# A change to a kernel

A Trainium2 kernel in Tile. Each change is traced through the code before it is run; then its result is given, and at the end why.

## The inputs

From the reference program:

~~~python
D_MODEL = 1024
BATCH = 1
SEQ = 512
DEPTH = 1
DEC_BATCH = 1
DEC_SEQ = 512
PAST_LEN = 128
N_HEADS = 16
N_KV_HEADS = 4
HEAD_DIM = 64
Q_PER_KV = N_HEADS // N_KV_HEADS
WINDOW = 128
BLOCK = 128
N_BUCKETS = 32
MAX_DISTANCE = 128
ATTN_Q = N_HEADS * HEAD_DIM
ATTN_KV = N_KV_HEADS * HEAD_DIM
NEG_INF = -1e30
SSM_WIDTH = D_MODEL
SSM_GROUP = 16
SSM_GROUPS = SSM_WIDTH // SSM_GROUP
SSM_STATE = 64
N_DIR = 2
DT_MIN = 0.001
DT_MAX = 0.1
D_FF = 4 * D_MODEL
EPS = 1e-6
IN_SPLITS = (ATTN_Q, ATTN_Q + ATTN_KV, ATTN_Q + 2 * ATTN_KV,
             ATTN_Q + 2 * ATTN_KV + SSM_WIDTH,
             ATTN_Q + 2 * ATTN_KV + SSM_WIDTH + D_MODEL)
IN_COLS = ATTN_Q + 2 * ATTN_KV + SSM_WIDTH + 2 * D_MODEL
kernel_name = "hybrid_s5_window_gqa_encoder"
_drawn_inputs = setup_inputs
def setup_inputs(seed: int = 0) -> dict:
    key = jax.random.key(seed)
    ks = jax.random.split(key, 24)
    nrm = jax.random.normal
    f32 = jnp.float32
    G, P, C = SSM_GROUPS, SSM_STATE, SSM_GROUP
    lam_im_base = jnp.broadcast_to(jnp.pi * jnp.arange(P, dtype=f32), (DEPTH, N_DIR, G, P))
    return {
        "x_prompt": nrm(ks[0], (BATCH, SEQ, D_MODEL), f32),
        "x_sample": nrm(ks[1], (DEC_BATCH, DEC_SEQ, D_MODEL), f32),
        "rel_table": 0.2 * nrm(ks[2], (N_BUCKETS, N_HEADS), f32),
        "ln1": 1.0 + 0.02 * nrm(ks[3], (DEPTH, D_MODEL), f32),
        "w_in": nrm(ks[4], (DEPTH, D_MODEL, IN_COLS), f32) * D_MODEL ** -0.5,
        "q_gain": 1.0 + 0.02 * nrm(ks[5], (DEPTH, HEAD_DIM), f32),
        "k_gain": 1.0 + 0.02 * nrm(ks[6], (DEPTH, HEAD_DIM), f32),
        "sink": 0.5 * nrm(ks[7], (DEPTH, N_HEADS), f32),
        "lam_re": -0.5 + 0.01 * nrm(ks[8], (DEPTH, N_DIR, G, P), f32),
        "lam_im": lam_im_base + 0.01 * nrm(ks[9], (DEPTH, N_DIR, G, P), f32),
        "log_dt": jax.random.uniform(ks[10], (DEPTH, N_DIR, G), f32,
                                     math.log(DT_MIN), math.log(DT_MAX)),
        "b_re": nrm(ks[11], (DEPTH, N_DIR, G, P, C), f32) * (2.0 * C) ** -0.5,
        "b_im": nrm(ks[12], (DEPTH, N_DIR, G, P, C), f32) * (2.0 * C) ** -0.5,
        "c_re": nrm(ks[13], (DEPTH, N_DIR, G, C, P), f32) * (2.0 * P) ** -0.5,
        "c_im": nrm(ks[14], (DEPTH, N_DIR, G, C, P), f32) * (2.0 * P) ** -0.5,
        "d_skip": nrm(ks[15], (DEPTH, SSM_WIDTH), f32),
        "w_glu": nrm(ks[16], (DEPTH, D_MODEL, D_MODEL), f32) * D_MODEL ** -0.5,
        "b_glu": 0.01 * nrm(ks[17], (DEPTH, D_MODEL), f32),
        "w_out": nrm(ks[18], (DEPTH, D_MODEL, D_MODEL), f32) * D_MODEL ** -0.5,
        "ln2": 1.0 + 0.02 * nrm(ks[19], (DEPTH, D_MODEL), f32),
        "w_up": nrm(ks[20], (DEPTH, D_MODEL, D_FF), f32) * D_MODEL ** -0.5,
        "w_down": nrm(ks[21], (DEPTH, D_FF, D_MODEL), f32) * D_FF ** -0.5,
    }
def setup_inputs(seed=0):
    import zlib
    import numpy as np
    out = dict(_drawn_inputs(seed))
    spreads = {}
    factors = {'rel_table': 4.861,
     'ln1': 8.0,
     'q_gain': 8.0,
     'k_gain': 8.0,
     'sink': 8.0,
     'lam_re': 64.0,
     'lam_im': 19.862,
     'log_dt': 160.856,
     'b_re': 38.84,
     'b_im': 39.208,
     'c_re': 37.603,
     'c_im': 39.056,
     'b_glu': 64.0,
     'ln2': 8.66}
    for name, (base, spread) in spreads.items():
        noise = np.random.default_rng([zlib.crc32(name.encode()), seed]).standard_normal(out[name].shape)
        drawn = base * np.exp(spread * noise) if base else spread * noise
        out[name] = __import__('jax').numpy.asarray(drawn.astype(out[name].dtype))
    for name, factor in factors.items():
        out[name] = (out[name] * factor).astype(out[name].dtype)
    return out
~~~

## The kernel

This version passes the check below. Parts that the changes do not touch are left out, as marked.

~~~python
import itertools
import math
from contextlib import ExitStack
import numpy as np
import concourse.bass as bass
import concourse.tile as tile
from concourse import mybir
from concourse.masks import make_identity
from concourse._compat import with_exitstack
F32 = mybir.dt.float32
F32R = mybir.dt.float32r
I32 = mybir.dt.int32
# ... lines 13 to 15 left out
P = 128
D = 1024
SEQ = 512
NTOK = 1024
NT = NTOK // P
KT = D // P
NSEQ = 2
HALF = 512
CB = 256
N_HEADS = 16
N_KV = 4
G = 4
HD = 64
BLOCK = 128
NB = SEQ // BLOCK
# ... lines 31 to 34 left out
GROUPS = 64
STATE = 64
CH = 16
T = 8
NCHUNK = SEQ // T
SB = 8
SI = 4
SG = 4
SH = 2
# ... lines 44 to 55 left out
def hybrid_layer(ctx, tc, x, rel, onehot, ln1, w_qkv, w_ug, vectors, lam, coefs, w_glu, w_out, ln2,
                 w_up, w_down, out):
    nc = tc.nc
    V, S, PE, GP, SP = nc.vector, nc.scalar, nc.tensor, nc.gpsimd, nc.sync
    DRAM, PSUM = bass.MemoryType.DRAM, bass.MemoryType.PSUM
    const = ctx.enter_context(tc.tile_pool(name="const", bufs=1))
    small = ctx.enter_context(tc.tile_pool(name="small", bufs=4))
    dram = ctx.enter_context(tc.tile_pool(name="dram", bufs=1, space=DRAM))
    front = ExitStack()
    ps_acc = front.enter_context(tc.tile_pool(name="ps_acc", bufs=3, space=PSUM))
    ps_s = front.enter_context(tc.tile_pool(name="ps_s", bufs=2, space=PSUM))
    ps_t = front.enter_context(tc.tile_pool(name="ps_t", bufs=2, space=PSUM))
    ps_o = front.enter_context(tc.tile_pool(name="ps_o", bufs=1, space=PSUM))
    opers = ExitStack()
    def acc():
        return ps_acc.tile([P, 512], F32, tag="acc", name="acc")
    def tps():
        return ps_t.tile([P, 512], F32, tag="tps", name="tps")
# ... lines 74 to 81 stand in the diff
    ga_scr = dram.tile([KT, P, NTOK], F32, name="ga_scr")
    gs_scr = dram.tile([KT, P, NTOK], F32, name="gs_scr")
    mix_scr = dram.tile([KT, P, NTOK], F32, name="mix_scr")
    x1_scr = dram.tile([NTOK, D], F32, name="x1_scr")
    a_scr = dram.tile([7, P, NPAIR, HALF], F32, name="a_scr")
    rs_scr = dram.tile([NSEQ, N_HEADS, HALF], F32, name="rs_scr")
    line_one = dram.tile([N_HEADS, LINE], F32, name="line_one")
    line_scr = dram.tile([N_HEADS, P, LINE], F32, name="line_scr")
    ident = const.tile([P, P], F32, name="ident")
    make_identity(nc, ident)
    neg_half = const.tile([P, 16], F32, name="neg_half")
# ... lines 93 to 95 left out
    bglu_sb, gain_q, gain_k, nsink = [vec[:, a:b] for a, b in ((0, 8), (8, 9), (9, 10), (10, 26))]
    dd = vec[:, 26:58].rearrange("p (x g) -> p x g", g=2)
    def load_column(src, sub):
        hi = cpool.tile([P, KT, P], F32R, tag="c_hi", name="c_hi")
        lo = cpool.tile([P, KT, P], F32R, tag="c_lo", name="c_lo")
        for i in range(2):
            sl = slice(i * KT // 2, (i + 1) * KT // 2)
            raw = cpool.tile([P, KT // 2, P], F32, tag="c_raw", name="c_raw")
            SP.dma_start(raw, src[:, sl, :])
            S.copy(hi[:, sl, :], raw)
            sub(lo[:, sl, :], raw, hi[:, sl, :].bitcast(F32))
        return hi, lo
    def normed_rows(xt, gain_bc, pool):
        junk = pool.tile([P, D], F32, tag="rn_x", name="rn_junk")
        ss = small.tile([P, 1], F32, tag="ss", name="ss")
        S.activation(junk, xt, AF.Square, scale=D ** -0.5, accum_out=ss)
        rs = small.tile([P, 1], F32, tag="rs", name="rs")
        GP.tensor_scalar_add(ss, ss, EPS)
        GP.tensor_tensor(rs, ss, neg_half[:, 0:1], op=ALU.pow)
        xn = pool.tile([P, D], F32, tag="rn_xn", name="rn_xn")
        V.scalar_tensor_tensor(xn, xt, rs, gain_bc, op0=ALU.mult, op1=ALU.mult)
        return xn
    def turn_rows(xn, kq, dst_hi, dst_lo, col):
        ps = tps()
        for i in range(4):
            kk = kq * 4 + i
            PE.transpose(ps[:, i * P:(i + 1) * P], xn[:, kk * P:(kk + 1) * P], ident)
        psv = ps.rearrange("p (k t) -> p k t", k=4)
        h = dst_hi[:, kq * 4:kq * 4 + 4, col:col + P]
        S.copy(h, psv)
        V.tensor_sub(dst_lo[:, kq * 4:kq * 4 + 4, col:col + P], psv, h.bitcast(F32))
    def mm3(ps, a, b, first, last):
# ... lines 128 to 144 stand in the diff
    cpool = cpool_cm.__enter__()
    evp_cm = tc.tile_pool(name="evp", bufs=2)
    evp = evp_cm.__enter__()
    er = cf.tile([P, 9, GROUPS], F32, name="er")
    ei = cf.tile([P, 9, GROUPS], F32, name="ei")
    br_p = cf.tile([P, GROUPS, T], F32, name="br_p")
    bi_p = cf.tile([P, GROUPS, T], F32, name="bi_p")
    fr = cf.tile([P, GROUPS], F32, name="fr")
    fi = cf.tile([P, GROUPS], F32, name="fi")
    es = cf.tile([P, 9, GROUPS], F32, name="es")
    bs_p = cf.tile([P, GROUPS, T], F32, name="bs_p")
    dmask = vec_pad[:, 64:64 + CH]
    lbt = cf.tile([P, 2, SB, 64], F32, name="lbt")
    columns = [("u", U_BLK + c) for c in range(KT)] + [("a", GA_BLK + c) for c in range(KT)] + [("s", GS_BLK + c) for c in range(KT)]
    loaded, key_tiles, sigmoids = [], [], set()
    phase = {"next": 0, "raw": [], "units": 2 * 3 * KT * NSEQ * len(columns) + 3 * KT * NT, "gelu": False}
    def fetch():
# ... lines 162 to 165 left out
        if i < len(columns):
            shape, src = [P, KT // 2, P], w_ug[columns[i][1]]
# ... lines 168 to 170 left out
        phase["raw"] = [cpool.tile(shape, F32, tag="c_raw", name="c_raw") for _ in range(2)]
        for b, raw in enumerate(phase["raw"]):
            SP.dma_start(raw, src[:, b * shape[1]:(b + 1) * shape[1], :])
    def split(b):
        if not phase["raw"]:
            return
        raw = phase["raw"].pop(0)
        k, n = raw.shape[1:]
        if b == 0:
            loaded.append([cpool.tile([P, 2 * k, n], F32R, tag=tag, name=tag) for tag in ("c_hi", "c_lo")])
        hi, lo = [q[:, b * k:(b + 1) * k, :] for q in loaded[-1]]
# ... lines 182 to 185 left out
    def products(w, s, finish, splits=False):
        ps = acc()
        for n in range(3 * KT):
            k, p = divmod(n, 3)
            wi, hi = [(0, 0), (0, 1), (1, 0)][p]
# ... lines 191 to 198 left out
        dst = evp.tile([P, NTOK], F32, tag="ev", name="up" if kind == "u" else "sg")
# ... lines 200 to 214 left out
    def key_products():
        for t in range(NT):
            if t % 4 == 0:
                key_tiles.append(evp.tile([P, 4, N_KV, HD], F32, tag="ev", name="keys"))
            kt = key_tiles[-1][:, t % 4]
            ps = acc()[:, 0:CB]
            for n in range(3 * KT):
                k, p = divmod(n, 3)
                hi, lo = loaded[len(columns) + k // 4]
# ... lines 224 to 239 left out
    def fillers():
        (one, store_one), (two, store_two) = column(0), column(1)
        yield from one[0]
        for _ in range(8):
# ... lines 244 to 249 left out
        for i in range(2, len(columns)):
            parts, store = column(i)
# ... lines 252 to 264 left out
    order.enter_context(tc.manual_schedule(engines={mybir.EngineType.PE, mybir.EngineType.Pool}))
    with tc.tile_pool(name="xin", bufs=2, reuse_waits="tile") as xin, tc.tile_pool(name="ssmc", bufs=1) as sc:
# ... lines 267 to 299 left out
        ps = ps_o.tile([P, 512], F32, tag="po", name="line")
# ... lines 301 to 331 left out
        S.activation(sh, ang, AF.Sin, scale=0.5)
# ... lines 333 to 341 left out
        for n in (1, 2, 4):
            a, b = slice(1, n + 1), slice(n + 1, 2 * n + 1)
            tr, ti = [t[:, n:n + 1, :].to_broadcast([P, n, GROUPS]) for t in (pr, pi)]
            t1, t2 = tm1[:, 0:n], tm2[:, 0:n]
# ... lines 346 to 374 left out
    with tc.tile_pool(name="hst", bufs=1) as hp:
# ... lines 376 to 384 left out
        with tc.tile_pool(name="ssmt", bufs=2) as sp:
            def tables(c):
# ... lines 387 to 405 left out
                for q in range(SB // SG):
                    g0 = c * SB + q * SG
# ... lines 408 to 470 left out
                V.tensor_mul(dg, dv[:, :, None].to_broadcast([P, SB // 2, CH]),
                             dmask[:, None, :].to_broadcast([P, SB // 2, CH]))
                V.tensor_add(ks[:, :, 8, :], ks[:, :, 8, :], dg)
                lv = lag_scr[:, gs].rearrange("c (q e g) l n -> e c q g l n", e=2, g=SH)
                for e in range(2):
                    kv = ks[e * 64:(e + 1) * 64].rearrange("p (q g) n c -> p q g n c", g=SH)
                    for q in range(SB // SG):
                        GP.dma_start(lv[e, :, q, :, 8:15, :], kv[0:16, q, :, 0:7, :])
                        GP.dma_start(lv[e, :, q, :, 0:7, :], kv[16:32, q, :, 1:8, :])
                        GP.dma_start(lv[e, :, q, :, 7, :], kv[32:48, q, :, 8, :])
            pull(144)
            for c in range(KT):
                tables(c)
        coef_cm.__exit__(None, None, None)
        for t in range(T):
            GP.dma_start(toep_scr[:, t], lag_scr[:, :, 7 - t:15 - t, :].rearrange("c g l n -> c g (l n)"))
        with tc.tile_pool(name="ssmo", bufs=2) as sp:
            def load_batch(g0):
                u_sb = sp.tile([P, SB, NSEQ * NCHUNK], F32, tag="u_sb", name="u_sb")
                GP.dma_start(u_sb, u_scr[g0:g0 + SB].rearrange("g c t k -> (c t) g k"))
                toep = sp.tile([P, SB, T, CH], F32, tag="toep", name="toep")
                GP.dma_start(toep.rearrange("p g t c -> p g (t c)"),
                             toep_scr[:, :, g0:g0 + SB].rearrange("c t g n -> (c t) g n"))
                return u_sb, toep
            def load_table(g0):
                ctab = sp.tile([P, SI, 2, 9 * CH], F32, tag="ctab", name="ctab_in", bufs=3)
                GP.dma_start(ctab.rearrange("p g r n -> p (g r n)"),
                             ct_scr[:, g0:g0 + SI].rearrange("p g r n -> p (g r n)"))
                return ctab
            ahead = [load_batch(0)]
            ahead_c = [load_table(0), load_table(SI), load_table(2 * SI)]
            ahead.append(load_batch(SB))
# ... lines 503 to 510 stand in the diff
                V.tensor_add(h[:, i + 1], t1, t2)
                pull(15)
            phase["gelu"] = True
            pull(32)
            def state_rows(q):
                st = sp.tile([P, 2, SH, NSEQ, NCHUNK], F32, tag="st", name="st", bufs=3)
                hv = h[:, :, :, q * SH:(q + 1) * SH, :].rearrange("p k r g s -> p r (g s) k")
                sv = st.rearrange("p r g s k -> p r (g s) k")
                V.tensor_copy(sv[64:128], hv[64:128, :, :, ::-1])
                if q % 2 == 0:
                    S.copy(sv[0:64], hv[0:64])
# ... lines 522 to 535 stand in the diff
                    o = ps[:, g * P:(g + 1) * P]
                    PE.matmul(o, toep[:, g0 % SB + g].rearrange("p t c -> p (t c)"), u_sb[:, g0 % SB + g, :],
                              start=True, stop=False)
                    for ri in range(2):
                        PE.matmul(o, ctab[:, g0 % SI + g, ri, 0:T * CH],
# ... lines 541 to 557 stand in the diff
        ap.tile([P, 40], F32, name="apart", bufs=1)
        kn = ac.tile([P, NT, N_KV, HD], F32, name="kn")
        va = ac.tile([P, NT, N_KV, P], F32R, name="va")
        def rows_block(w, t, fn):
            ps = acc()
            for k in range(KT):
                hi, lo = w[k // 4]
                mm3(ps[:, 0:CB], [q[:, k, (t % 4) * P:(t % 4 + 1) * P] for q in hT[t // 4]],
                    [hi[:, k % 4, :], lo[:, k % 4, :]], k == 0, k == KT - 1)
            fn(t, ps[:, 0:CB])
        def v_evac(t, ps):
            psv = ps.rearrange("p (h d) -> p h d", h=N_KV)
            S.copy(va[:, t, :, 0:HD], psv)
            V.tensor_sub(va[:, t, :, HD:P], psv, va[:, t, :, 0:HD].bitcast(F32))
        steps = [(j, sq) for j in range(N_KV) for sq in range(NSEQ)]
        weights, keys, queries, biases = {}, {}, {}, {}
        def weight_pieces(j):
            weights[j] = []
            pool = ap if j % 2 == 0 else cpool
            def piece(i):
                if i % 2 == 0:
                    weights[j].append((pool.tile([P, KT // 2, CB], F32R, tag="c_hi", name="w_hi"),
                                       pool.tile([P, KT // 2, CB], F32R, tag="c_lo", name="w_lo")))
                hi, lo = weights[j][-1]
                sl = slice(i % 2 * 2, i % 2 * 2 + 2)
                raw = cpool.tile([P, 2, CB], F32, tag="c_raw", name="w_raw")
                SP.dma_start(raw, w_qkv[Q_BLK + j][:, i * 2:i * 2 + 2, :])
                S.copy(hi[:, sl, :], raw)
                return lambda: V.tensor_sub(lo[:, sl, :], raw, hi[:, sl, :].bitcast(F32))
            return [lambda i=i: piece(i) for i in range(4)]
        def load_biases(j):
            biases[j] = []
            for h in range(G):
                bias = ap.tile([P, 3 * BLOCK], F32, tag="bias", name="bias", bufs=5)
                SP.dma_start(bias, bass.AP(line_scr.tensor, line_scr.offset + (j * G + h) * P * LINE + BLOCK - 1,
                                           [[LINE - 1, P], [1, 3 * BLOCK]]))
                biases[j].append(bias)
        def key_copies(j, sq):
            kd = ap.tile([P, 4, 2, HD], F32, tag="qn", name="kd")
            GP.tensor_copy(kd, kn[:, sq * 4:sq * 4 + 4, j, None, :].to_broadcast([P, 4, 2, HD]))
            return kd
        def key_turn(j, sq, kd):
            kh = ap.tile([P, HALF], F32R, tag="kh", name="kh")
            kl = ap.tile([P, HALF], F32R, tag="kl", name="kl")
            keys[j, sq] = (kh, kl)
            ps = tps()
            for t in range(4):
                PE.transpose(ps[:, t * P:(t + 1) * P], kd[:, t].rearrange("p a d -> p (a d)"), ident)
            S.activation(kh, ps, AF.Copy, scale=gain_k)
            V.scalar_tensor_tensor(kl, ps, gain_k, kh.bitcast(F32), op0=ALU.mult, op1=ALU.subtract)
# ... lines 608 to 614 stand in the diff
                for i in range(self.k, min(self.k + n, 3 * KT)):
                    k, p = divmod(i, 3)
                    hi, lo = weights[j][k // 4]
                    act, w = [(0, hi), (0, lo), (1, hi)][p]
                    PE.matmul(self.ps, hT[sq][act][:, k, col:col + P], w[:, k % 4, :], start=i == 0, stop=i == 3 * KT - 1)
                self.k += n
            def square(self):
                self.psv = self.ps.rearrange("p (h d) -> p h d", h=G)
                self.sq = ap.tile([P, G, HD], F32, tag="sq", name="sq", bufs=1)
                S.activation(self.sq, self.psv, AF.Square, scale=HD ** -0.5)
            def power(self):
                ms = small.tile([P, G], F32, tag="ms", name="ms")
                V.reduce_sum(ms, self.sq, axis=AX.X)
                self.rq = small.tile([P, G], F32, tag="rq", name="rq")
                GP.tensor_scalar_add(ms, ms, EPS)
                GP.tensor_tensor(self.rq, ms, neg_half[:, 0:G], op=ALU.pow)
            def norm(self):
# ... lines 632 to 638 stand in the diff
                self.ptv = self.pt[0:64].rearrange("p (h t) -> p h t", h=G)
                self.dst = queries[self.key][:, :, self.t * P:(self.t + 1) * P]
                S.activation(self.dst[0:64], self.ptv, AF.Copy, scale=gain_q[0:64])
            def low(self):
                V.scalar_tensor_tensor(self.dst[64:128], self.ptv, gain_q[0:64], self.dst[0:64].bitcast(F32),
                                       op0=ALU.mult, op1=ALU.subtract)
        class Unit:
            def __init__(self, j, sq, qb, sums, ya):
                self.j, self.sq, self.qb, self.sums, self.ya = j, sq, qb, sums, ya
                self.k0, self.k1 = max(qb - 1, 0), min(qb + 2, NB)
                self.nkb, self.nk = self.k1 - self.k0, (self.k1 - self.k0) * P
                self.tails = []
                self.p = ap.tile([P, G, 1 + 3 * BLOCK], F32, tag="p", name="p", bufs=3)
                GP.tensor_copy(self.p[:, :, 0], nsink[:, j * G:(j + 1) * G])
                self.nmx = small.tile([P, G], F32, tag="nmx", name="nmx")
                self.s, self.pt, self.hl = {}, {}, {}
            def scores(self, h):
                ps = self.s[h] = sps()
                qs = queries[self.j, self.sq][:, h, self.qb * P:(self.qb + 1) * P]
                for i, kk in enumerate(keys[self.j, self.sq]):
                    PE.matmul(ps[:, 0:self.nk], qs, kk[:, self.k0 * P:self.k1 * P], start=i == 0, stop=i == 1)
            def largest(self, h):
                hh, b0 = self.j * G + h, (self.k0 - self.qb + 1) * P
                V.tensor_tensor_reduce(self.p[:, h, 1:1 + self.nk], self.s[h][:, 0:self.nk],
                                       biases[self.j][h][:, b0:b0 + self.nk], -1.0,
                                       nsink[:, hh:hh + 1], ALU.add, ALU.min, self.nmx[:, h:h + 1])
            def exp(self, h):
                p = self.p[:, h, 0:1 + self.nk]
                S.activation(p, p, AF.Exp, bias=self.nmx[:, h:h + 1], scale=-1.0,
                             accum_out=self.sums[:, h, self.qb:self.qb + 1])
            def turn(self, i):
                pt = self.pt[i] = tps()
                for h in range(G):
                    PE.transpose(pt[:, h * P:(h + 1) * P], self.p[:, h, 1 + i * P:1 + (i + 1) * P], ident)
            def high(self, i):
                ph = ap.tile([P, 512], F32R, tag="ph", name="ph")
                S.copy(ph, self.pt[i])
                self.hl[i] = [ph]
            def low(self, i):
                pl = ap.tile([P, 512], F32R, tag="pl", name="pl")
                V.tensor_sub(pl, self.pt[i], self.hl[i][0].bitcast(F32))
                self.hl[i].append(pl)
            def value(self, i, part):
                if i == 0 and part == 0:
                    self.po = ps_o.tile([P, 512], F32, tag="po", name="po")
                vv = va[:, self.sq * 4 + self.k0 + i, self.j, :]
                PE.matmul(self.po, vv, self.hl[i][part], start=i + part == 0, stop=i == self.nkb - 1 and part == 1)
            def lower_part(self):
                self.ol = ap.tile([64, G, P], F32, tag="ol", name="ol", bufs=1)
                S.copy(self.ol, self.po[64:128].rearrange("p (h t) -> p h t", h=G))
            def add(self):
                pov = self.po[0:64].rearrange("p (m e t) -> p m e t", m=2, e=2)
                olv = self.ol.rearrange("p (m e) t -> p m e t", m=2)
                for e in range(2):
                    V.tensor_add(self.ya[e * 64:(e + 1) * 64, :, self.qb * P:(self.qb + 1) * P], pov[:, :, e], olv[:, :, e])
        class Divide:
            def __init__(self, j, sq, sums, ya, last=False):
                self.j, self.sq, self.sums, self.ya, self.last = j, sq, sums, ya, last
                self.queue = GP if last else SP
            def invert(self):
                self.rs = small.tile([P, G * NB], F32, tag="rsum", name="rsum", bufs=2)
                V.reciprocal(self.rs, self.sums.rearrange("p h b -> p (h b)"))
            def turn(self):
                j, sq = self.j, self.sq
                pt = tps()
                PE.transpose(pt[0:G * NB, 0:P], self.rs, ident)
                row = ap.tile([G * NB, P], F32, tag="row", name="row", bufs=1)
                S.copy(row, pt[0:G * NB, 0:P])
                self.queue.dma_start(rs_scr[sq, j * G:(j + 1) * G, :].rearrange("h (b t) -> (h b) t", b=NB), row)
                self.fac = (ap.tile([P, 2, HALF], F32, tag="ya", name="fac") if self.last
                            else evp.tile([P, 2, HALF], F32, tag="ev", name="fac"))
                for e in range(2):
                    src = rs_scr[sq, j * G + e, :]
                    self.queue.dma_start(self.fac[e * 64:(e + 1) * 64],
                                         bass.AP(rs_scr.tensor, src.offset, [[0, 64], [2 * HALF, 2], [1, HALF]]))
            def multiply(self):
                j, sq = self.j, self.sq
# ... lines 716 to 721 stand in the diff
                hi, lo = [pool.tile([P, KT // 2, CB], F32R, tag=t, name=n) for t, n in (("c_hi", "w_hi"), ("c_lo", "w_lo"))]
                raw = ap.tile([P, KT // 2, CB], F32, tag=tag, name="w_in", bufs=bufs)
                SP.dma_start(raw, src[:, e * 4:e * 4 + 4, :])
                for sl in (slice(0, 2), slice(2, 4)):
                    S.copy(hi[:, sl, :], raw[:, sl, :])
                    V.tensor_sub(lo[:, sl, :], raw[:, sl, :], hi[:, sl, :].bitcast(F32))
                halves.append((hi, lo))
            return halves
        for sq in range(NSEQ):
            SP.dma_start(kn[:, sq * 4:sq * 4 + 4], key_tiles[sq])
        w_q = whole_block(w_qkv[Q_BLK], ap, "ya", 2)
        weights[0] = w_q
        w_v = whole_block(w_qkv[V_BLK], cpool, "p", 3)
        load_biases(0)
        kd = key_copies(0, 0)
        rows = None
        for t in range(4):
            new = Tile(0, 0, t)
            new.project(3 * KT)
            new.square()
            new.power()
            new.norm()
            if rows:
                rows.turn()
                rows.high()
                rows.low()
            rows = new
            rows_block(w_v, t, v_evac)
            if t == 0:
# ... lines 751 to 766 stand in the diff
                nxt = steps[i + 1] if i + 1 < len(steps) else None
                sums = small.tile([P, G, NB], F32, tag="sm", name="sm", bufs=2)
# ... lines 769 to 783 stand in the diff
                    cur.largest(0)
                    if qb == 3 and late:
                        late.multiply()
                    cur.scores(1)
                    if owed:
                        owed.add()
                    cur.largest(1)
                    if n3:
                        prev.turn(0)
                        prev.high(0)
                    project(6)
                    if n3:
                        prev.low(0)
                    cur.exp(0)
                    cur.exp(1)
                    if rows and not rows.qn:
                        rows.norm()
                    if qb == 0 and nxt:
                        kd = key_copies(*nxt)
                    if div:
                        div.invert()
                    cur.scores(2)
                    cur.largest(2)
                    if n3:
                        prev.turn(1)
                        prev.high(1)
                    project(4)
                    if n3:
                        prev.value(0, 0)
                    project(2)
                    cur.exp(2)
                    cur.scores(3)
                    if lower:
                        lower()
                        lower = None
# ... lines 819 to 824 left out
                    if n3 > 2:
                        prev.turn(2)
                    if kd:
                        key_turn(*nxt, kd)
                    if div:
                        div.turn()
                    project(4)
                    if rows:
                        rows.high()
                        rows.low()
                    if n3 > 2:
                        prev.high(2)
                    if n3:
                        prev.value(1, 0)
                    cur.exp(3)
                    if n3 > 2:
                        prev.low(2)
                    project(4)
                    if n3:
                        prev.value(1, 1)
                    project(4)
                    if n3 > 2:
                        prev.value(2, 0)
                        prev.value(2, 1)
                    if new:
                        new.square()
                    if n3:
                        prev.lower_part()
                    if extra:
                        lower = extra.pop(0)()
                    if qb == 1:
                        late = div
                    owed, prev, rows = prev, cur, new
# ... lines 858 to 890 stand in the diff
    wpool_cm = tc.tile_pool(name="wpool", bufs=1, side="right", reuse_waits="tile")
    wpool = wpool_cm.__enter__()
    def row_piece(w, half, k, raw):
        SP.dma_start(raw, w_out[half, :, k])
        S.copy(w[0][:, k], raw)
        V.tensor_sub(w[1][:, k], raw, w[0][:, k].bitcast(F32))
    w_rows = [slot(wpool), None]
# ... lines 898 to 904 stand in the diff
                for t_, scr in zip(ab_, (mix_scr, ga_scr, gs_scr)):
                    GP.dma_start(t_, scr[m, :, s * HALF:(s + 1) * HALF])
                at, ga, gs_ = ab_
                for gate, blk in ((ga, GA_BLK), (gs_, GS_BLK)):
# ... lines 909 to 920 stand in the diff
                V.tensor_sub(mt[1][:, m, :], gl, mt[0][:, m, :].bitcast(F32))
            row_piece(w_rows[0], 0, m, cpool.tile([P, HALF], F32, tag="c_raw", name="w_raw"))
    cpool_cm.__exit__(None, None, None)
    t4p_cm = tc.tile_pool(name="t4p", bufs=1, reuse_waits="tile")
    t4p = t4p_cm.__enter__()
    w_rows[1] = slot(slot_a)
    b0, b1, t23 = mixT[0], mixT[1], slot(slot_b)
    t4 = [t4p.tile([P, 4, HALF], F32R, name=f"t4_{i}") for i in range(2)]
    B11, B21 = [[q[:, k:k + 4, :] for q in b0] for k in (0, 4)]
    T1, B22 = [[q[:, k:k + 4, :] for q in b1] for k in (0, 4)]
    T2, T3 = [[q[:, k:k + 4, :] for q in t23] for k in (0, 4)]
    T4 = [q[:, 0:4, :] for q in t4]
    fpre_cm = tc.tile_pool(name="fpre", bufs=2, reuse_waits="tile")
    fpre = fpre_cm.__enter__()
    first = []
    with tc.tile_pool(name="rn2", bufs=2, reuse_waits="tile") as rn2:
        ln2_bc = rn2.tile([P, D], F32, name="ln2_bc", bufs=1)
        SP.dma_start(ln2_bc, ln2.to_broadcast([P, D]))
        for k in range(KT):
            row_piece(w_rows[1], 1, k, rn2.tile([P, HALF], F32, tag="w_raw", name="w_raw", bufs=3))
        def rows_of(sq, t):
            return slice((sq * 4 + t) * P, (sq * 4 + t + 1) * P)
        def out_half(x1, sq, t, b):
            ps = acc()
            for k in range(KT):
                mm3(ps, [q[:, k, t * P:(t + 1) * P] for q in mixT[sq]], [q[:, k, :] for q in w_rows[b]],
                    k == 0, k == KT - 1)
            xs = x1[:, b * HALF:(b + 1) * HALF]
            V.tensor_add(xs, ps, xs)
        for t in range(NT // 2):
# ... lines 951 to 958 left out
            if t == 0:
                for i in range(2):
                    raw = rn2.tile([P, 4, P], F32, tag="w_raw", name="f_raw", bufs=3)
                    SP.dma_start(raw, w_up[0, :, i])
                    hi = fpre.tile([P, 4, P], F32R, tag="f_hi", name="f_hi")
                    lo = fpre.tile([P, 4, P], F32R, tag="f_lo", name="f_lo")
# ... lines 965 to 1007 left out
    ps_m = ctx.enter_context(tc.tile_pool(name="ps_m", bufs=8, space=PSUM, reuse_waits="tile"))
    def bank():
        return ps_m.tile([P, HALF], F32, tag="bank", name="bank")
    with tc.tile_pool(name="up", bufs=2, reuse_waits="tile") as fp:
        turn = itertools.count()
        def parts(src):
            i = next(turn) % KT
            hi, lo = [q[:, i, :].rearrange("p (k n) -> p k n", k=4) for q in ring]
# ... lines 1016 to 1044 left out
        for r in range(NPAIR):
            raw = fp.tile([P, 4, 4, P], F32, tag="u_raw", name="u_raw")
# ... lines 1047 to 1067 left out
            t1 = combine(V.tensor_add, a21, a22, "t1")
            put_a(5, t1)
            t2 = combine(V.tensor_sub, t1, a11, "t2")
# ... lines 1071 to 1078 left out
    with tc.tile_pool(name="downb", bufs=1, side="right", reuse_waits="tile") as db, \
            tc.tile_pool(name="down", bufs=2, side="right", reuse_waits="tile") as dp, \
            tc.tile_pool(name="down0", bufs=2, side="right", reuse_waits="tile") as d0, \
            tc.tile_pool(name="downc", bufs=1, reuse_waits="tile") as dc:
# ... lines 1083 to 1087 left out
        def product_d(n):
            ps = [bank() for _ in range(4)]
            for r in range(0, NPAIR, 2):
# ... lines 1091 to 1093 left out
                new = {1: (k1, 0, 0), 5: (k2, 0, 1), 6: (k3, 1, 1), 2: (k3, 1, 0)}.get(n)
# ... lines 1095 to 1101 left out
                for src, tag in ((a, "a"), (b, "b")):
                    hi = (d0 if tag == "a" else dp).tile([P, 2, HALF], F32R, tag=tag + "_hi", name=tag + "_hi")
                    lo = dp.tile([P, 2, HALF], F32R, tag=tag + "_lo", name=tag + "_lo")
# ... lines 1105 to 1119 left out
        ps = product_d(1)
# ... lines 1121 to 1125 left out
        ps = product_d(5)
# ... lines 1127 to 1131 left out
        ps = product_d(6)
# ... lines 1133 to 1135 left out
        ps = product_d(3)
# ... lines 1137 to 1140 left out
        ps = product_d(7)
# ... lines 1142 to 1146 left out
        ps = product_d(2)
# ... lines 1148 to 1150 left out
        ps = product_d(4)
# ... lines 1152 to 1207 left out
def kernel(**inputs):
# ... lines 1209 to 1212 left out
    for name, a in layout(inputs).items():
        arrays[f"in_{name}_dram"] = a
        args.append(nc.dram_tensor(f"in_{name}_dram", a.shape, mybir.dt.from_np(a.dtype), kind="ExternalInput").ap())
# ... lines 1216 to 1221 left out
~~~

## The check

Each version is built for the chip and then run in the instruction-level simulator with its race detector on. The run must end, and the outputs must be finite and agree with the reference within bounds. A version can fail by a data race, a semaphore race, a deadlock, NaN or inf, wrong values, a read of memory that it has not written, or a refusal by the build. The simulator fills memory that was never written with NaN and refuses most reads of bytes that still belong to an earlier tile. Tile gives a tile its slot at its first write; tiles of one tag take their slots in the order in which the code first writes them, while other ready work may be reordered; a deadlock over slots is found when the kernel is built. The race detector takes semaphore waits and drains, with what follows from them, as order. Queue order serves between TensorE's matmuls and transposes, except in the row-tile case below; on another engine it does not order a compute instruction's write after an earlier compute instruction's read, whatever the distance. It also counts as data races, when nothing orders them, two engines on one PSUM bank and 32-partition quadrant, reads included; two matmuls from different row tiles of one tiling mode into one bank and quadrant; and two Pool instructions in which different Q7 cores both read or both write the same 16 partitions, the cores being counted from each operand's start partition. A wait on an engine's compute instruction covers its earlier compute instructions. Most reads of SBUF or PSUM bytes last written under another tensor's name are refused, padding included.

## Change 1, to the kernel above

~~~diff
--- before.py
+++ after.py
@@ -74,8 +74,8 @@
     def sps():
         return ps_s.tile([P, 512], F32, tag="sps", name="sps")
     u_scr = dram.tile([GROUPS, CH, T, NSEQ * NCHUNK], F32, name="u_scr")
-    y_scr = dram.tile([T, CH, GROUPS, NSEQ * NCHUNK], F32, name="y_scr")
-    y2_scr = dram.tile([GROUPS, CH, T, NSEQ * NCHUNK], F32, name="y2_scr")
+    y_scr = dram.tile([2, T, CH, GROUPS, NSEQ * NCHUNK], F32, name="y_scr")
+    y2_scr = dram.tile([2, GROUPS, CH, T, NSEQ * NCHUNK], F32, name="y2_scr")
     ct_scr = dram.tile([P, GROUPS, 2, 9 * CH], F32, name="ct_scr")
     toep_scr = dram.tile([CH, T, GROUPS, T * CH], F32, name="toep_scr")
     lag_scr = dram.tile([CH, GROUPS, 15, CH], F32, name="lag_scr")
@@ -128,17 +128,16 @@
         PE.matmul(ps, a[0], b[0], start=first, stop=False)
         PE.matmul(ps, a[0], b[1], start=False, stop=False)
         PE.matmul(ps, a[1], b[0], start=False, stop=last)
-    def proj_T(w, m, act):
-        ps = acc()
-        for k in range(KT):
-            ws = [t[:, k, m * P:(m + 1) * P] for t in w]
-            mm3(ps, ws, [t[:, k, :] for t in act], k == 0, k == KT - 1)
-        return ps
+    def glu_step(ps, w, k, s):
+        rows = [q[:, k % 4].rearrange("p (t s k) -> p t s k", t=T, s=NSEQ)[:, :, s, :] for q in yT[k // 4]]
+        for p, (wi, yi) in enumerate(((0, 0), (0, 1), (1, 0))):
+            PE.matmul(ps, w[wi][:, k, :], rows[yi], start=k + p == 0, stop=k == KT - 1 and p == 2)
+            yield
     def slot(pool):
         return [pool.tile([P, KT, HALF], F32R, tag=f"act{i}", name=f"act{i}") for i in range(2)]
-    hpool_cm = tc.tile_pool(name="hpool", bufs=1, side="right")
-    hpool = hpool_cm.__enter__()
-    hT = [[hpool.tile([P, KT, HALF], F32R, name=f"hT{s}_{i}") for i in range(2)] for s in range(NSEQ)]
+    slot_a = opers.enter_context(tc.tile_pool(name="slot_a", bufs=1, side="right", reuse_waits="tile"))
+    slot_b = opers.enter_context(tc.tile_pool(name="slot_b", bufs=1, side="right", reuse_waits="tile"))
+    hT = [slot(slot_b), slot(slot_a)]
     coef_cm = tc.tile_pool(name="coef", bufs=1, side="right")
     cf = coef_cm.__enter__()
     cpool_cm = tc.tile_pool(name="cpool", bufs=2)
@@ -503,8 +502,7 @@
             order.close()
             order.enter_context(tc.manual_schedule(engines={mybir.EngineType.PE, mybir.EngineType.Activation, mybir.EngineType.DVE}))
             for i in range(1, NCHUNK - 1):
-                t1 = sp.tile([P, 2, GROUPS, NSEQ], F32, tag="t1", name="t1", bufs=1)
-                t2 = sp.tile([P, 2, GROUPS, NSEQ], F32, tag="t2", name="t2", bufs=1)
+                t1, t2 = [sp.tile([P, 2, GROUPS, NSEQ], F32, tag="st", name=n, bufs=3) for n in ("t1", "t2")]
                 V.tensor_mul(t1, h[:, i], a8r)
                 V.tensor_mul(t2, h[:, i, ::-1], a8i)
                 V.tensor_add(t1, t1, h[:, i + 1])
@@ -522,14 +520,22 @@
                 else:
                     V.tensor_copy(sv[0:64], hv[0:64])
                 return st
+            def rounded(y, parts, g):
+                S.copy(parts[0][:, g:g + SH, :], y)
+                return lambda: V.tensor_sub(parts[1][:, g:g + SH, :], y, parts[0][:, g:g + SH, :].bitcast(F32))
+            def store_y(parts, ga):
+                for e in range(2):
+                    S.dma_start(y_scr[e, :, :, ga:ga + SI].rearrange("t c g k -> (t c) (g k)"),
+                                parts[e].rearrange("p g k -> p (g k)").bitcast(F32))
             states = [state_rows(0), state_rows(1)]
+            remainder = full = None
             for q in range(GROUPS // SH):
                 g0 = q * SH
                 if g0 % SB == 0:
                     u_sb, toep = ahead.pop(0)
-                    ysb = sp.tile([P, SB, NSEQ * NCHUNK], F32, tag="ysb", name="ysb")
                 if g0 % SI == 0:
                     ctab = ahead_c.pop(0)
+                    ysp = [sp.tile([P, SI, NSEQ * NCHUNK], F32R, tag=f"y{n}", name=f"y{n}") for n in ("hi", "lo")]
                 st = states.pop(0)
                 ps = sps()
                 for g in range(SH):
@@ -541,17 +547,23 @@
                                   st[:, ri, g].rearrange("p s k -> p (s k)"), start=False, stop=ri == 1)
                 if q + 2 < GROUPS // SH:
                     states.append(state_rows(q + 2))
-                S.activation(ysb[:, g0 % SB:g0 % SB + SH, :].rearrange("p g k -> p (g k)"), ps[:, 0:SH * P],
-                             AF.Gelu_apprx_tanh)
+                if remainder:
+                    remainder()
+                if full:
+                    store_y(*full)
+                    full = None
+                yg = sp.tile([P, SH, NSEQ * NCHUNK], F32, tag="yg", name="yg")
+                S.activation(yg.rearrange("p g k -> p (g k)"), ps[:, 0:SH * P], AF.Gelu_apprx_tanh)
+                remainder = rounded(yg, ysp, g0 % SI)
+                if (g0 + SH) % SI == 0:
+                    full = ysp, g0 + SH - SI
                 pull(-(-(phase["units"] - 84) // (GROUPS // SH - q)))
                 if (g0 + SH) % SI == 0 and g0 + SH + 2 * SI < GROUPS:
                     ahead_c.append(load_table(g0 + SH + 2 * SI))
                 if (g0 + SH) % SB == 0 and g0 + SH + SB < GROUPS:
                     ahead.append(load_batch(g0 + SH + SB))
-                if (g0 + SH) % SB == 0:
-                    ga = g0 + SH - SB
-                    S.dma_start(y_scr[:, :, ga:ga + SB].rearrange("t c g k -> (t c) (g k)"),
-                                ysb.rearrange("p g k -> p (g k)"))
+            remainder()
+            store_y(*full)
             pull(phase["units"])
             order.close()
     with tc.tile_pool(name="att", bufs=2, reuse_waits="tile") as ap, tc.tile_pool(name="attc", bufs=1, reuse_waits="tile") as ac:
@@ -608,7 +620,7 @@
             queries[j, sq] = ap.tile([P, G, HALF], F32R, tag="qa", name="qa")
         class Tile:
             def __init__(self, j, sq, t):
-                self.key, self.t, self.k, self.qn = (j, sq), t, 0, None
+                self.key, self.t, self.k, self.qn, self.pt = (j, sq), t, 0, None, None
                 self.ps = acc()[:, 0:CB]
             def project(self, n):
                 (j, sq), col = self.key, self.t * P
@@ -632,7 +644,7 @@
                 self.qn = ap.tile([P, G, HD], F32, tag="qn", name="qn")
                 V.tensor_mul(self.qn, self.psv, self.rq[:, :, None].to_broadcast([P, G, HD]))
             def turn(self):
-                self.pt = acc()
+                self.pt = self.pt or acc()
                 for h in range(G):
                     PE.transpose(self.pt[0:64, h * P:(h + 1) * P], self.qn[:, h], ident)
             def high(self):
@@ -716,6 +728,35 @@
                 V.tensor_mul(self.ya, self.ya, self.fac)
                 self.queue.dma_start(mix_scr[2 * j:2 * j + 2, :, sq * HALF:(sq + 1) * HALF].rearrange("m p t -> p m t"),
                                      self.ya)
+        glu_w, glu_ps = {}, {}
+        def glu_pieces(m, pool):
+            def piece(i):
+                if i == 0:
+                    glu_w[m] = [pool.tile([P, KT, P], F32R, tag=tag, name="g" + tag) for tag in ("c_hi", "c_lo")]
+                hi, lo = [q[:, i * KT // 2:(i + 1) * KT // 2, :] for q in glu_w[m]]
+                raw = cpool.tile([P, KT // 2, P], F32, tag="c_raw", name="c_raw")
+                SP.dma_start(raw, w_glu[m][:, i * KT // 2:(i + 1) * KT // 2, :])
+                S.copy(hi, raw)
+                return lambda: V.tensor_sub(lo, raw, hi.bitcast(F32))
+            return [lambda i=i: piece(i) for i in range(2)]
+        def load_y(m):
+            if m % 4 == 0:
+                yT.append([q.rearrange("p (m s) k -> p m (s k)", s=2) for q in slot((slot_b, slot_a)[m // 4])])
+            for e in range(2):
+                SP.dma_start(yT[-1][e][:, m % 4, :].bitcast(F32), y2_scr[e, m * 8:(m + 1) * 8].rearrange("g c t k -> (g c) (t k)"))
+        def glu_products(group):
+            for key in group:
+                glu_ps[key] = acc()
+            for k in range(KT):
+                for m, s in group:
+                    yield from glu_step(glu_ps[m, s], glu_w[m], k, s)
+        def early_products():
+            yield from glu_products([(0, 0), (0, 1)])
+            yield from glu_products([(1, 0)])
+        early = early_products()
+        def glu_pull(n):
+            for _ in itertools.islice(early, n):
+                pass
         def whole_block(src, pool, tag, bufs):
             halves = []
             for e in range(2):
@@ -751,16 +792,18 @@
                 key_turn(0, 0, kd)
         for t in range(4, NT):
             rows_block(w_v, t, v_evac)
-        def nop(*_):
-            pass
         def pieces_of(i):
             if i == 0:
                 return weight_pieces(1)
+            if i == 6:
+                return glu_pieces(0, ap)
+            if i == 7:
+                return glu_pieces(1, cpool) + glu_pieces(2, cpool)
             if i % 2 == 1:
                 pending[:] = weight_pieces(i // 2 + 2) if i // 2 + 2 < N_KV else []
                 return pending[:2]
             return pending[2:]
-        pending = []
+        pending, yT = [], []
         prev = owed = lower = None
         with tc.manual_schedule(engines={mybir.EngineType.PE, mybir.EngineType.Activation, mybir.EngineType.DVE}):
             for i, (j, sq) in enumerate(steps):
@@ -769,15 +812,19 @@
                 ya = ap.tile([P, 2, HALF], F32, tag="ya", name="ya")
                 extra = pieces_of(i)
                 for qb in range(NB):
-                    if 1 <= i < 3:
-                        t = (i - 1) * NB + qb
-                        SP.dma_start(y2_scr[:, :, t, :].rearrange("g c k -> c g k"), y_scr[t])
+                    if 1 <= i < 5:
+                        e, t = divmod((i - 1) * NB + qb, T)
+                        GP.dma_start(y2_scr[e, :, :, t, :].rearrange("g c k -> c g k"), y_scr[e, t])
+                    for m in {6: (qb,), 7: ((4, 5), (6,), (7,), ())[qb]}.get(i, ()):
+                        load_y(m)
                     cur = Unit(j, sq, qb, sums, ya)
                     n3 = prev.nkb if prev else 0
                     div = Divide(*steps[i - 1], *done) if qb == 1 and i > 0 else None
                     new = Tile(*nxt, qb) if nxt else None
-                    project = new.project if new else nop
+                    project = new.project if new else lambda n: glu_pull(n // 2)
                     kd = None
+                    if rows and not nxt:
+                        rows.pt = acc()
                     if rows and not rows.qn:
                         rows.power()
                     cur.scores(0)
@@ -858,33 +905,23 @@
                     if nxt and qb == NB - 1 and sq == 1:
                         load_biases(nxt[0])
                 done = sums, ya
-                if i == len(steps) - 2:
-                    hpool_cm.__exit__(None, None, None)
-                    slot_a = opers.enter_context(tc.tile_pool(name="slot_a", bufs=1, side="right", reuse_waits="tile"))
-                    slot_b = opers.enter_context(tc.tile_pool(name="slot_b", bufs=1, side="right", reuse_waits="tile"))
-                    yT = [slot(slot_b), slot(slot_a)]
-        owed.add()
-        for k in range(prev.nkb):
-            prev.turn(k)
-            prev.high(k)
-            prev.low(k)
-            prev.value(k, 0)
-            prev.value(k, 1)
-        prev.lower_part()
-        prev.add()
-        div = Divide(*steps[-1], *done, True)
-        div.invert()
-        div.turn()
-        div.multiply()
-        for m in range(KT):
-            yr = (ap if m % 2 else evp).tile([P, T, NSEQ, NCHUNK], F32, tag="c_lo" if m % 2 else "ev", name="yr")
-            SP.dma_start(yr.rearrange("p t s k -> p (t s k)"),
-                         y2_scr[m * 8:(m + 1) * 8].rearrange("g c t k -> (g c) (t k)"))
-            for sy in range(NSEQ):
-                yv = yr[:, :, sy, :].rearrange("p t k -> p k t")
-                hi = yT[sy][0][:, m, :].rearrange("p (k t) -> p k t", t=T)
-                S.copy(hi, yv)
-                V.tensor_sub(yT[sy][1][:, m, :].rearrange("p (k t) -> p k t", t=T), yv, hi.bitcast(F32))
+            owed.add()
+            glu_pull(6)
+            for k in range(prev.nkb):
+                prev.turn(k)
+                prev.high(k)
+                prev.low(k)
+                glu_pull(4)
+            for k in range(prev.nkb):
+                prev.value(k, 0)
+                prev.value(k, 1)
+            prev.lower_part()
+            prev.add()
+            div = Divide(*steps[-1], *done, True)
+            div.invert()
+            glu_pull(24)
+            div.turn()
+            div.multiply()
     evp_cm.__exit__(None, None, None)
     slot_c = opers.enter_context(tc.tile_pool(name="slot_c", bufs=1, side="right", reuse_waits="tile"))
     slot_d = opers.enter_context(tc.tile_pool(name="slot_d", bufs=1, side="right", reuse_waits="tile"))
@@ -898,7 +935,7 @@
     mixT = [slot(slot_c), slot(slot_d)]
     with tc.tile_pool(name="glu", bufs=3, reuse_waits="tile") as gpool:
         for m in range(KT):
-            w = load_column(w_glu[m], V.tensor_sub)
+            w = glu_w[m] if m in glu_w else load_column(w_glu[m], V.tensor_sub)
             for s in range(NSEQ):
                 mt = mixT[s]
                 ab_ = [gpool.tile([P, HALF], F32, tag=f"mx{i}", name=f"mx{i}") for i in range(3)]
@@ -909,12 +946,18 @@
                     if (blk + m, s) not in sigmoids:
                         S.activation(gate, gate, AF.Sigmoid)
                 yy = gpool.tile([P, HALF], F32, tag="yy", name="yy", bufs=1)
-                V.tensor_add(yy, yT[s][0][:, m, :].bitcast(F32), yT[s][1][:, m, :].bitcast(F32))
+                parts = [q[:, m % 4].bitcast(F32).rearrange("p (t s k) -> p t s k", t=T, s=NSEQ)[:, :, s, :] for q in yT[m // 4]]
+                V.tensor_add(yy.rearrange("p (k t) -> p t k", t=T), *parts)
                 V.tensor_mul(gs_, gs_, yy)
                 V.tensor_mul(at, at, ga)
-                ps = proj_T(w, 0, yT[s])
+                ps = glu_ps.get((m, s))
+                if ps is None:
+                    ps = acc()
+                    for k in range(KT):
+                        for _ in glu_step(ps, w, k, s):
+                            pass
                 gl = gpool.tile([P, HALF], F32, tag="gl", name="gl", bufs=2)
-                S.activation(gl, ps, AF.Sigmoid, bias=bglu_sb[:, m:m + 1])
+                S.activation(gl.rearrange("p (k t) -> p k t", t=T), ps.rearrange("p (t k) -> p k t", t=T), AF.Sigmoid, bias=bglu_sb[:, m:m + 1])
                 V.tensor_mul(gl, gl, gs_)
                 V.tensor_add(gl, gl, at)
                 S.copy(mt[0][:, m, :], gl)
~~~

### Trace

1. Hunks in order.
- `y_scr`, `y2_scr` gain a leading hi/lo axis of 2.
- `proj_T` is replaced by the generator `glu_step`; `hT` moves into `slot_b`, `slot_a` (tags `act0`, `act1`, bufs 1).
- `t1`, `t2` take tag `st`, bufs 3.
- `rounded`, `store_y` added; tags `yhi`, `ylo`, `yg` replace `ysb`; stores go per SI = 4 groups.
- `Tile.pt` may be taken early from `acc()`.
- `glu_pieces`, `load_y`, `glu_products`, `glu_pull` added: tags `c_hi`, `c_lo`, `c_raw`, `act*`, `acc`.
- `pieces_of` gains i = 6, 7; the re-layout DMA runs 16 times on GP; the tail moves inside the manual schedule.
- The GLU loop uses `glu_w`, `glu_ps`, and a permuted token order.

2. Scan slots. Trip i writes t1 then t2 under `st`; both die at `V.tensor_add(h[:, i + 1], t1, t2)`. Two live tiles fit in three slots, all on DVE in code order. Size: t1 is 2·64·2·4 = 1024 B, `st` 2·2·2·64·4 = 2048 B, so the tag keeps its size. Later, `st` holds states q, q+1, q+2: three, as before.

3. Y stores. q = 0: `ysp` new, gelu to `yg`, high copy of groups 0:2. q = 1: `remainder()` writes low 0:2, high 2:4, `full = ysp, 0`. q = 2: new `ysp` declared, `remainder()` writes low 2:4 of the old `parts` held by the closure, then `store_y` with ga = 0. q = 31: g0 = 62, `full = ysp, 60`; the two lines after the loop finish it. Groups 0..63 are covered for both e. The `.bitcast(F32)` source meets an F32 destination, so no cast falls on the ACT queue. Space: `ysb` 8192 B and t1/t2 2048 B go; 4096 + 4096 + 2048 B come. Equal at 10240 B.

4. Re-layout. `divmod((i - 1) * NB + qb, T)` for i = 1..4 runs 0..15: e = 0, 1 and t = 0..7. All of `y2_scr` is written by step 4, and the first read is `load_y(0)` at i = 6; Tile tracks the DRAM tile. Each DMA has 16·64 runs of 512 B, 64 per engine.

5. Can `yT[0]` take the slots of `hT[0]` in time? steps[6] = (3,0), steps[7] = (3,1). `Tile(*nxt, qb)` for (3,0) projects in step 5, the last printed reader of `hT[0]` (`slot_b`). `load_y(0)` at i = 6, qb = 0 follows. `hT[1]` (`slot_a`) is read through step 6, and `load_y(4)` comes at i = 7, qb = 0. For the slot, SP waits there on earlier PE work. Lines 162 to 262 also read `hT` and are left out; they precede attention.

6. Weight tags. `ap` `c_hi` (bufs 2) holds both halves of `weights[2]`, last read in step 4; `glu_w[0]` is written from the end of i = 6, qb = 0. `cpool` holds `weights[3]`, read through step 6; `glu_w[1]` is written at i = 7, qb = 0, 1 and `glu_w[2]` at qb = 2, 3. Sizes match: 8·128·4 = 4·256·4 = 4096 B. The last `lower` of each step runs in the next qb, except the one returned at i = 7, qb = 3: the tail has no `lower()` call. That lambda writes `lo[:, 4:8]` of `glu_w[2]`. Does anything printed run it? `lower = extra.pop(0)()` is the last statement touching it. After the loop come `owed.add()`, the tail, and the GLU loop, and none names `lower`; the hunk at 858 prints only `load_biases` and `done = sums, ya`. So the low half for k = 4..7 of column 2 is never written.

7. Early pulls. `project` is called with 6, 4, 2, 4, 4, 4 in printed lines, summing to 24 = 3·KT, so lines 819 to 824 need add none. Halved: 3+2+1+2+2+2 = 12 matmuls per qb, 48 in step 7. The first group has 8·2·3 = 48: qb 0 covers k = 0, 1; qb 1 k = 2, 3; qb 2 k = 4, 5; qb 3 k = 6, 7. Reads against writes: `glu_w[0]` is complete at i = 6, qb = 2. k = 4, 5 read `yT[1]` rows loaded at qb 0; k = 6 and 7 were loaded at qb 1 and 2. The tail pulls 6 + 4·2 + 24 = 38 ≥ 24, finishing (1,0); `glu_w[1]` low halves were written in qb 1 and qb 2.

8. `acc` slots (3). At i = 7, qb = 0 `rows` is Tile (3,1,3), holding `ps`. `rows.pt = acc()` is declared, but slots go at first write. `project(6)` pulls 3 matmuls into (0,0); `rows.norm()` releases `ps`; `project(4)` writes (0,1); `rows.turn()` (left out, before `rows.high()`) writes `pt`. Peak is three, and `pt` takes the bank freed by `norm`, earlier on DVE. `rows` becomes None afterwards. (1,0) takes the third bank after `rows.low()`. The tail uses `tps` and `po` only. In the GLU loop (0,0), (0,1) are evacuated at m = 0 before (1,1) calls `acc()`. No cycle forms. Each group has its own bank, so interleaved `start=True` flags do not meet; the Trainium skill, PSUM — Partial Sum Buffer, limits the cleared region to the output's bank.

9. Layout. `yT[..][e][:, m % 4]` has 1024 columns (t, s, k), from `"(g c) (t k)"` with the inner 128 = (s k). `rows` selects s: [128, 8, 64], 512 columns, so `ps` is in (t k) order. `yy` viewed "p (k t) -> p t k" and `gl` viewed "p k t" against `ps` viewed "p k t" both restore token k·8+t. `load_y` writes through an F32 bitcast of an F32R tile, with values already rounded; both sides are F32, so SP does not cast. Whether the builder accepts such a producer for an F32R matmul, the Trainium skill does not say.

10. Following step 6. At m = 2, `w = glu_w[2]` and `glu_ps.get((2, 0))` is None, so `glu_step` runs k = 0..7. With `(wi, yi)` = (1, 0) at k = 4 the matmul reads `w[1][:, 4, :]`, the `c_lo` tile of `glu_w[2]`. Only `lo[:, 0:4]` was written, by the `lower()` in qb 3. Bytes 2048..4095 of that slot were last written as `w_lo` of `weights[3]`. The read of bytes held under another tensor's name is refused. Was the pattern harmless before? `pieces_of(7)` returned an empty list, since 7//2 + 2 = 5 ≥ 4, so no lambda was left pending. Now four pieces fill all four qb of the last step.

11. Weighing. Slot order, counts and layouts close in steps 2 to 9. `glu_w[0]` lives in `ap` and is read only inside that pool's scope. The unrun `lower` is certain on every schedule and is first met at m = 2, s = 0, k = 4. A build refusal over the F32R producer or the larger early footprint (unchanged for `hT`, 64 KiB) would come sooner but is not shown by any printed line. The forecast is a refused read of stale bytes in `glu_w[2]`'s low tile.

Verdict before the run: it reads memory that it has not written, or goes out of bounds (chance of passing: 6 in 100).

### Result

The version read memory that it had not written, or went out of bounds.

~~~text
RuntimeError: Attempt to read data for sbuf tensor gc_lo_8040 (id: 1155) accessed memory that's potentially conflicting with
  - w_lo_6623 (line 592, id: 950)
~~~

## Trying a fix

Steps 6 and 10 found it. The message's `gc_lo_8040` is the `c_lo` tile of `glu_w[2]`, and `w_lo_6623` the half of `weights[3]` that held its slot. The tail must run the last pending `lower`, inside the manual schedule while `cpool` is open.

~~~diff
--- before.py
+++ after.py
@@ -907,4 +907,5 @@
                 done = sums, ya
             owed.add()
+            lower()
             glu_pull(6)
             for k in range(prev.nkb):
~~~

The four pieces of i = 7 leave exactly one lambda after qb = 3, so `lower` is callable and writes `lo` for k = 4..7 before m = 2 reads it. Its `raw` and high half are already written by code placed earlier, so the one added DVE instruction waits on nothing behind it, and no tile or slot is added. The remaining risk is a later fault in the permuted GLU layout or the reused slots, hidden until now. Chance of passing: 87 in 100.

The patched version passed the check.

The run confirms that one call of `lower()` in the tail is enough for the check; the patched version was not run on a chip. The patch cures the fault and gives up no part of the change. The cause's "must run the last pending `lower`, inside the manual schedule" is too strict. `cpool` stays open through the GLU loop, so by the code a call after the schedule but before m = 2 would also serve.

## Why change 1 failed

The rule is the check's: most reads of bytes last written under another tensor's name are refused, and this matmul's read of its weights is one of them. A lambda handed to the next qb needs a next qb, or a call after the loop. Before the change the last step had no pieces, so the same hand-off left nothing pending. By the code, a chip would multiply query-weight remainders in place of the GLU remainders for half the contraction of column 2; the size of that error is not run.

The trace in hindsight. Step 6 decided it, and step 10 followed it to the read. Step 7's counts hold as well: "`project` is called with 6, 4, 2, 4, 4, 4" matches the printed lines, and its sums 24, 12 and 48 recount correctly. Step 9 holds too: the code views `gl` as "p (k t) -> p k t" and `ps` as "p (t k) -> p k t", so both are in (k, t) order, and its conclusion that token k·8+t is restored holds. The patched version settles, for the builder and simulator only, the doubt of steps 9 and 11 on the F32R producer and the slot order of steps 5 and 8. Steps 5, 7 and 8 rested in part on left-out lines (`hT` readers, 819 to 824, the place of `rows.turn()`).

To carry over. Where a loop defers the second half of a piece to its next trip, and a change adds pieces to the last step, count pieces against trips and check that the closure left by the final trip is called after the loop and before its result is read.
